# A change to a kernel

A Trainium2 kernel in raw Bass. Each change is traced through the code before it is run; then its result is given, and at the end why.

## The inputs

From the reference program:

~~~python
D_MODEL = 1024
BATCH = 1
SEQ = 1024
DEPTH = 1
DEC_BATCH = 8
DEC_SEQ = 8
PAST_LEN = 4096
PAGE_SIZE = 128
HEAD_DIM = 64
W_A = D_MODEL // 2
W_B = D_MODEL // 4
W_C = D_MODEL // 4
W_MIX = W_A + W_B + W_C
H_A = W_A // HEAD_DIM
KV_A = 2
REP_A = H_A // KV_A
Q_COLS = H_A * HEAD_DIM
KV_COLS = KV_A * HEAD_DIM
L_CMP = 32
SEL_BLOCK = 64
TOP_K = 16
N_LOCAL_FORCED = 2
FORCE_SCORE = 1.0e4
WINDOW = 512
WIN_QBLK = 128
SEL_QBLK = 64
CONV_B = 31
GN_GROUPS = 4
CONV_C = 4
LRU_BLOCKS = 4
LRU_BW = W_C // LRU_BLOCKS
LRU_C = 8.0
NUM_BUCKETS = 32
MAX_DISTANCE = 128
SM_SCALE = HEAD_DIM ** -0.5
EPS = 1e-6
NEG = -1e30
_SIZES = (Q_COLS, KV_COLS, KV_COLS, KV_COLS, KV_COLS, KV_COLS, KV_COLS, 3 * H_A, W_A, 2 * W_B, W_B, W_C, W_C)
D_IN = Q_COLS + 6 * KV_COLS + 3 * H_A + W_A + 3 * W_B + 2 * W_C
kernel_name = 'hymba_nsa_conformer_rglru_step'
~~~

The reference program's inputs, by name, type and shape:

~~~text
x_prompt: float32 [1, 1024, 1024]
x_sample: float32 [8, 8, 1024]
cache_cmp_k: float32 [1, 320, 128, 2, 64]
cache_cmp_v: float32 [1, 320, 128, 2, 64]
cache_sel_k: float32 [1, 320, 128, 2, 64]
cache_sel_v: float32 [1, 320, 128, 2, 64]
cache_win_k: float32 [1, 8, 512, 2, 64]
cache_win_v: float32 [1, 8, 512, 2, 64]
state_conv_b: float32 [1, 8, 30, 256]
state_conv_c: float32 [1, 8, 3, 256]
state_rglru: float32 [1, 8, 256]
page_table: int32 [8, 32]
rel_bias: float32 [32, 8]
g_pre: float32 [1, 1024]
g_post: float32 [1, 1024]
w_in: float32 [1, 1024, 3096]
w_out: float32 [1, 1024, 1024]
w_cmp_k: float32 [1, 32, 64]
w_cmp_v: float32 [1, 32, 64]
conv_b_w: float32 [1, 31, 256]
conv_b_b: float32 [1, 256]
gn_gain: float32 [1, 256]
gn_bias: float32 [1, 256]
w_pw_b: float32 [1, 256, 256]
conv_c_w: float32 [1, 4, 256]
conv_c_b: float32 [1, 256]
w_lru_a: float32 [1, 4, 64, 64]
b_lru_a: float32 [1, 256]
w_lru_x: float32 [1, 4, 64, 64]
b_lru_x: float32 [1, 256]
lru_lambda: float32 [1, 256]
~~~

## The kernel

This version passes the check below. Parts that the changes do not touch are left out, as marked.

~~~python
from contextlib import ExitStack
import numpy as np
import concourse.bass as bass
from concourse import mybir
F32 = mybir.dt.float32
I32 = mybir.dt.int32
ALU = mybir.AluOpType
ACT = mybir.ActivationFunctionType
X = mybir.AxisListType.X
P = 128
D = 1024
T = 1024
NB = 8
DS = 8
S = NB * DS
TOK = T + S
NT = T // P
KD = D // P
HD = 64
G = 2
R = 4
H = G * R
PAST = 4096
PAGE = 128
NPAGE = PAST // PAGE
WIN = 512
L_CMP = 32
SEL = 64
NBLK = PAST // SEL
NCB = PAST // L_CMP
# ... lines 31 to 36 left out
NEG = -1e30
FORCE = 1e4
Q = S
# ... lines 40 to 46 left out
GLU_V, GLU_G, XC, ZB, ZC, QT, KC, VC, KS, VS, KW, VW, ZA = 0, 2, 4, 6, 8, 10, 14, 15, 16, 17, 18, 19, 20
# ... lines 48 to 51 left out
PAR_AT, NPAR = columns(PAR_COLS)
CST_AT, NCST = columns(CST_COLS)
NEAR = 4
# ... lines 55 to 119 left out
    b2, g, t, r = row // Q, row // 32 % G, row // R % DS, row % R
    o = np.zeros((P, 4, 3, P), np.float32)
    for pr in range(4):
# ... lines 123 to 127 left out
def program(nc, dram, outs, scratch):
    with ExitStack() as ctx:
        def sb(name, shape, dt=F32):
            return ctx.enter_context(nc.sbuf_tensor(name, shape, dt))
        def sem(name):
            return ctx.enter_context(nc.semaphore(name))
# ... lines 134 to 142 left out
        FREE = at["proj"] + 6 * TOK
# ... lines 144 to 147 left out
        proj_flat = main("proj")
        proj = proj_flat.rearrange("p (c t) -> p c t", c=NPROJ)
# ... lines 150 to 154 left out
        par = sb("par", [P, NPAR])
# ... lines 156 to 161 left out
        ident = c_("ident")
        pages = sb("pages", [P, NB], I32)
        row16 = sb("row16", [P, NB], I32)
        row8 = sb("row8", [P, NB, 2], I32)
# ... lines 166 to 172 left out
        vcn = sb("vcn", [P, NB, P])
# ... lines 174 to 179 left out
        late = sb("late", [P, 1536])
# ... lines 181 to 191 left out
        def bank(b, n=1):
            return PS[:, 512 * b:512 * (b + n)]
# ... lines 194 to 215 left out
        SEM = {}
# ... lines 217 to 648 left out
        def pe_startup(pe):
            pe.wait_ge(ld_cst, 16)
            def turn(n):
                pe.wait_ge(x_scaled, n + 1)
                rows = P if n < NT else S
                for h in range(2):
                    m = 2 * n + h
                    if m >= 2:
                        pe.wait_ge(xt_done, m - 1)
                    for k in range(4):
                        kk = 4 * h + k
                        last = pe.transpose(bank(6 + m % 2)[:, k * P:k * P + rows], xn[0:rows, n, kk * P:(kk + 1) * P], ident[0:rows, 0:rows])
                    last.then_inc(x_turned, 1)
# ... lines 662 to 766 left out
        def carve(a, n):
            return MAIN[:, a:a + n]
# ... lines 769 to 784 left out
        kd = carve(0, 2 * PAST).rearrange("p (b n) -> p b n", b=2)
        vd = carve(X0, 2 * PAST).rearrange("p (b n) -> p b n", b=2)
        selectors = carve(at["proj"] + 2 * TOK, 4 * 3 * P)
        NEW = PAST
        NEW_W = PAST + 3 * DS
        SN = PAST + 4 * DS + WIN
# ... lines 791 to 800 stand in the diff
        kct = late[:, 0:NB * P]
# ... lines 802 to 809 stand in the diff
        kcb, vc4 = extb_flat[:, 64:128], extb_flat[:, 128:256]
        mc, lc, top8 = extc_flat[:, 0:64], extc_flat[:, 64:128], extc_flat[:, 128:144]
        vn = cwb
        halves = carve(a1 + 8016, 256)
        pair4 = halves.rearrange("p (a n) -> p a n", a=4)
        kcn_flat = kcn[:, :, :].rearrange("p b c -> p (b c)")
# ... lines 816 to 829 stand in the diff
            SEM[n] = sem(n)
        kd_ld, vd_ld, kw_ld, vw_ld, dp_sb, dv = [[sem(f"{n}{b}") for b in range(2)] for n in
                                                               "kd_ld vd_ld kw_ld vw_ld dp_sb dv".split()]
        xo_ld, y_st = [sem(f"xo_ld{b}") for b in range(3)], [sem(f"y_st{b}") for b in range(3)]
        def wait_projections(eng, i=NPROJ // 2):
            for s in range(2):
                eng.wait_ge(proj_sb[s], i)
        def pe_natural(pe):
            wait_projections(pe)
            for n in range(9):
                w = P if n < NT else S
# ... lines 841 to 846 left out
        def act_natural(act):
            for n in range(9):
# ... lines 849 to 851 left out
                act.activation(o, i, ACT.Copy).then_inc(SEM["nat_sb"], 1)
        def wait_natural(eng):
            eng.wait_ge(SEM["nat_sb"], 9)
        def sp_natural(sp):
            for k, key in enumerate(("win_k", "win_v")):
                sp.dma_start(outs[11 + 2 * k][0, :, 0:WIN - DS].rearrange("b w g d -> b w (g d)"), dram[key][:, DS:, :]).then_inc(out_done, 16)
            wait_natural(sp)
            for s, o in ((2, 2), (3, 4), (4, 6), (0, 8)):
                sp.dma_start(outs[o][0, 0].rearrange("(n p) g d -> p n (g d)", p=P), nat[:, s, 0:NT, :]).then_inc(SEM["nat_out"], 16)
                sp.dma_start(outs[o + 1][0].rearrange("b t g d -> (b t) (g d)"), nat[0:S, s, 8, :]).then_inc(SEM["nat_out"], 16)
            for s, o in ((5, 10), (1, 12)):
                sp.dma_start(outs[o][0, 0].rearrange("(n p) g d -> p n (g d)", p=P), nat[:, s, NT - WIN // P:NT, :]).then_inc(SEM["nat_out"], 16)
# ... lines 864 to 894 left out
        def act_prompt_values(act):
            posted(act, M_VC)
            act.activation(vct, mail_bank(M_VC)[:, 0:P], ACT.Copy).then_inc(taken[M_VC % 2], 1)
# ... lines 898 to 906 left out
        def dve_prompt_cmp(dve):
            dve.wait_ge(taken[(M_PC + 3) % 2], (M_PC + 3) // 2 + 1)
            rows = sc.rearrange("p (h n) -> p h n", n=32)
# ... lines 910 to 915 left out
            dve.tensor_tensor(rows, rows, spread(mc), ALU.subtract).then_inc(SEM["cmp_max"], 1)
        def dve_prompt_norm(dve):
            rows = sc.rearrange("p (h n) -> p h n", n=32)
# ... lines 919 to 964 left out
        def dve_decode_queries(dve):
# ... lines 966 to 968 left out
            for g in range(G):
                rows = slice(g * HD, (g + 1) * HD)
# ... lines 971 to 997 left out
        def dve_decode_scores(dve):
# ... lines 999 to 1005 left out
            bias = dec_bias[:, 0:NCB].rearrange("p (o n) -> p o n", o=1).to_broadcast([P, 4, P])
# ... lines 1007 to 1011 left out
        def dve_decode_norm(dve):
# ... lines 1013 to 1020 left out
            two = scd.rearrange("p a (n k) -> p a n k", k=2)
# ... lines 1022 to 1074 left out
        STEPS, TILE_STEPS, TILE_PARTS, PARTS = [], {}, {}, []
# ... lines 1076 to 1089 left out
        NS = len(STEPS)
# ... lines 1091 to 1099 left out
        SIDE = []
# ... lines 1101 to 1104 left out
        SIDE = sorted(SIDE, key=lambda x: (x[0], -x[1]))
# ... lines 1106 to 1120 left out
        def act_pairs(act):
# ... lines 1122 to 1128 left out
            def exp(k):
                i, c, br, k0, nk_, kind, r0, heads = STEPS[k]
                for g in range(G):
                    act.wait_ge(SEM["s_max"], 2 * k + g + 1)
                    for h in range(heads):
                        u = c * 8 + (r0 + h) * 2 + g
                        last = act.activation(prob[:, k % 2, g, h * nk_ * P:(h + 1) * nk_ * P], score_set(k, g)[:, h * nk_ * P:(h + 1) * nk_ * P],
                                              ACT.Exp, scale=-1.0, bias=peaks_p[:, i % 2, u:u + 1], accum_out=sums[:, i % 2, u:u + 1])
                    last.then_inc(SEM["p_sb"], 1)
# ... lines 1138 to 1148 left out
        def dve_pairs(dve):
            def peak(k):
                i, c, br, k0, nk_, kind, r0, heads = STEPS[k]
                n = width(k)
                dve.wait_ge(SEM["s_ps"], k + 1)
                for g in range(G):
                    s = score_set(k, g)[:, 0:n]
                    u0 = c * 8 + r0 * 2 + g
                    m = peaks_p[:, i % 2, u0:u0 + 2 * heads - 1:2]
                    h = 1 + g * R + r0
                    if heads == 1 and kind == "near":
                        if n == 512:
                            v = s.rearrange("p (a n) -> p a n", a=2)
                            dve.tensor_tensor_reduce(v, v, diag[:, 0:h + 1:h, :], 1.0, BIG, ALU.add, ALU.min, m).then_inc(SEM["s_max"], 1)
                        else:
                            dve.tensor_tensor(s[:, n - 2 * P:], s[:, n - 2 * P:], diag[:, h, :], ALU.add)
                            dve.drain()
                            dve.tensor_reduce(m, s, X, ALU.min).then_inc(SEM["s_max"], 1)
                    else:
                        v = s.rearrange("p (h n) -> p h n", h=heads)
                        if kind == "near":
                            dve.tensor_tensor(v, v, diag[:, h:h + heads, 2 * P - nk_ * P:], ALU.add)
                            dve.drain()
                        if kind == "edge":
                            dve.tensor_tensor(v, v, c_("winmask").rearrange("p (o n) -> p o n", o=1).to_broadcast([P, heads, P]), ALU.add)
                            dve.drain()
                        dve.tensor_reduce(m, v, X, ALU.min).then_inc(SEM["s_max"], 1)
# ... lines 1176 to 1182 left out
                dve.tensor_copy(oraw[:, i % 2, c, :], bank(6)).then_inc(SEM["o_sb2"], 1)
# ... lines 1184 to 1195 left out
            def weights(i):
                pk, gp, w, top = views(i)
                l = sums[:, i % 2, 0:8 * TILE_PARTS[i]]
                gate = gate_n[:, i, H:3 * H].rearrange("p (b g r) -> p b r g", b=2, g=G)
# ... lines 1200 to 1218 left out
            def side(m):
# ... lines 1220 to 1224 left out
                    dve.tensor_copy(oo[:, i % 2, :], bank(7)).then_inc(SEM["side_sb"], 1)
                else:
                    o = oraw[:, i % 2, c, :]
                    dve.tensor_tensor(o, o, bank(7), ALU.mult).then_inc(SEM["side_sb"], 1)
# ... lines 1229 to 1246 left out
        def pool_pairs(pool):
            pool.wait_ge(SEM["za_silu"], 2)
            added = 0
            for m, (at_, i, kind, c) in enumerate(SIDE):
                if kind == "weight":
                    pool.wait_ge(SEM["side_sb"], m + 1)
# ... lines 1253 to 1256 left out
                    if c == TILE_PARTS[i] - 1:
                        pool.wait_ge(SEM["mixing"], added)
                        z = proj[:, ZA:ZA + R, i * P:(i + 1) * P]
                        pool.tensor_tensor(z, oo[:, i % 2, :].rearrange("p (r q) -> p r q", r=R), z, ALU.mult).then_inc(SEM["oz"], 1)
        def pe_pairs(pe):
# ... lines 1262 to 1265 left out
            def scores(k):
                i, c, br, k0, nk_, kind, r0, heads = STEPS[k]
                if k >= 2:
                    pe.wait_ge(SEM["p_sb"], 2 * (k - 2) + 2)
                for h in range(heads):
                    for g in range(G):
                        rows = slice(g * HD, (g + 1) * HD)
                        last = pe.matmul(score_set(k, g)[:, h * nk_ * P:(h + 1) * nk_ * P], proj[rows, QT + r0 + h, i * P:(i + 1) * P],
                                         proj[rows, (KS, KW)[br], k0 * P:(k0 + nk_) * P], start=True, stop=True)
                last.then_inc(SEM["s_ps"], 1)
            def turn(k):
                for g in range(G):
                    pe.wait_ge(SEM["p_sb"], 2 * k + g + 1)
                    if k >= 1:
                        pe.wait_ge(SEM["t_sb"], 2 * (k - 1) + g + 1)
                    for e in range(width(k) // P):
                        last = pe.transpose(bank(4 + g)[:, e * P:(e + 1) * P], prob[:, k % 2, g, e * P:(e + 1) * P], ident)
                    last.then_inc(SEM["t_ps"], 1)
            def values(k):
                i, c, br, k0, nk_, kind, r0, heads = STEPS[k]
                if r0 == 0 and PART_NO[i, c] > 0:
                    pe.wait_ge(SEM["o_sb2"], PART_NO[i, c])
                for g in range(G):
                    pe.wait_ge(SEM["t_sb"], 2 * k + g + 1)
                for e in range(nk_):
                    for g in range(G):
                        p = probt[:, k % 2, g, 0:width(k)].rearrange("p (h e q) -> p h e q", h=heads, e=nk_)[:, :, e, :]
                        o = bank(6)[g * HD:(g + 1) * HD, r0 * P:(r0 + heads) * P].rearrange("p (h q) -> p h q", h=heads)
                        last = pe.matmul(o, nat[:, br, k0 + e, g * HD:(g + 1) * HD], p, start=(e == 0), stop=(e == nk_ - 1))
                last.then_inc(SEM["pv_ps"], 1)
            def side(m):
                at_, i, kind, c = SIDE[m]
                if m > 0:
                    pe.wait_ge(SEM["side_sb"], m)
# ... lines 1300 to 1312 left out
            for k in range(LAST + 1):
                if 1 <= k <= NS:
                    values(k - 1)
                for m, item in enumerate(SIDE):
                    if item[0] == k:
                        side(m)
                if k < NS:
                    turn(k)
# ... lines 1321 to 1531 stand in the diff
        gpost_s = late[:, D:D + 512]
        xo = carve(X0, 3 * D).rearrange("p (b n) -> p b n", b=3)
        yb = carve(X0 + 3 * D, 2 * D).rearrange("p (b n) -> p b n", b=2)
        junk = carve(X0 + 5 * D, 512)
# ... lines 1536 to 1538 left out
        def x_parts(m, out):
            n, b = OUT[m], m % 3
            if n < NT:
                full = (outs[0][0] if out else dram["x_prompt"])[n * P:(n + 1) * P, :]
                return [(xo[:, b, h * 512:(h + 1) * 512], full[:, h * 512:(h + 1) * 512]) for h in range(2)]
            full = outs[1].rearrange("b t d -> (b t) d") if out else dram["x_sample"]
            return [(xo[S * h:S * (h + 1), b, 0:512], full[:, h * 512:(h + 1) * 512]) for h in range(2)]
# ... lines 1546 to 1558 stand in the diff
                for h, (here, there) in enumerate(x_parts(m, True)):
                    if h < HALVES[m]:
                        sp.wait_ge(SEM["y_out"], DONE[m] + h + 1)
# ... lines 1562 to 1564 left out
                    for here, there in x_parts(m + 3, False):
                        sp.dma_start(here, there).then_inc(xo_ld[m % 3], 16)
            for b in range(3):
# ... lines 1568 to 1574 stand in the diff
                if n < NT:
                    for h in range(2):
                        for k in range(KD):
# ... lines 1578 to 1580 left out
                        if h == 0 and m > 0 and OUT[m - 1] == NT:
                            pe.wait_ge(SEM["y_sq"], DONE[m])
                            for o in range(2):
                                for a in range(2):
# ... lines 1585 to 1597 stand in the diff
                    act.drain()
                    sq = ssq[:, 0:1] if n == NT else ssq[:, 1 + 2 * (m % 2) + h:2 + 2 * (m % 2) + h]
                    act.activation(junk, bank(2 * (m % 2) + h), ACT.Square, accum_out=sq).then_inc(SEM["y_sq"], 1)
                act.wait_ge(SEM["y_ms"], m + 1)
                act.activation(rstd[:, m:m + 1], rstd[:, m:m + 1], ACT.Sqrt).then_inc(SEM["y_rt"], 1)
        def dve_output(dve):
            dve.wait_ge(SEM["ld_gp"], 48)
            for m, n in enumerate(OUT):
# ... lines 1606 to 1615 left out
                else:
                    one, two = ssq[:, 1 + 2 * (m % 2):2 + 2 * (m % 2)], ssq[:, 2 + 2 * (m % 2):3 + 2 * (m % 2)]
# ... lines 1618 to 1621 left out
                    dve.scalar_tensor_tensor(root, two, 1.0 / D, root, ALU.mult, ALU.add).then_inc(SEM["y_ms"], 1)
# ... lines 1623 to 1826 left out
def lay_out(i):
# ... lines 1828 to 1845 left out
    rows = np.concatenate([pair(0, r) for r in range(R)] + [np.arange(512, 1024)])
# ... lines 1847 to 1849 left out
    def blocks(w):
        o = np.zeros((P, 2, P), np.float32)
        for c in range(2):
            for h in range(2):
                o[h * HD:(h + 1) * HD, c, h * HD:(h + 1) * HD] = w[2 * c + h]
        return o.reshape(P, -1)
    par = dict(g_pre=i["g_pre"][0].reshape(KD, P).T, conv_b_b=per_channel(i["conv_b_b"][0]),
# ... lines 1857 to 1862 left out
    return {
# ... lines 1864 to 1872 left out
        "w_out": k_major(w_out[rows]),
        "g_post": i["g_post"],
        "rel_bias": i["rel_bias"],
        "pages": np.repeat(i["page_table"].T, PAGE // L_CMP, 0),
        "w_cmp_k": i["w_cmp_k"].reshape(1, -1), "w_cmp_v": i["w_cmp_v"].reshape(1, -1),
# ... lines 1878 to 1884 stand in the diff
_WIN_P, _WIN_S = (1, 1, WIN, G, HD), (1, NB, WIN, G, HD)
_OUTS = [(1, T, D), (NB, DS, D)] + [_KV_P, _KV_S] * 4 + [_WIN_P, _WIN_S] * 2 \
    + [(1, 1, CB_W - 1, 256), (1, NB, CB_W - 1, 256), (1, 1, CC_W - 1, 256), (1, NB, CC_W - 1, 256), (1, 1, 256), (1, NB, 256)]
def kernel(**inputs):
# ... lines 1889 to 1891 left out
    arrays, dram = {}, {}
    for name, a in lay_out({k: np.asarray(v) for k, v in inputs.items()}).items():
        a = np.ascontiguousarray(a)
        arrays[f"in_{name}_dram"] = a
        dram[name] = nc.dram_tensor(f"in_{name}_dram", a.shape, mybir.dt.from_np(a.dtype), kind="ExternalInput").ap()
# ... lines 1897 to 1902 left out
~~~

## The check

Each version is built for the chip and then run in the instruction-level simulator with its race detector on. The run must end, and the outputs must be finite and agree with the reference within bounds. A version can fail by a data race, a semaphore race, a deadlock, NaN or inf, wrong values, a read of memory that it has not written, or a refusal by the build. The simulator fills memory that was never written with NaN and refuses most reads of bytes that still belong to an earlier tile.

## Change 1, to the kernel above

~~~diff
--- before.py
+++ after.py
@@ -791,10 +791,7 @@
         sd = carve(X0 + 8192, SN)
         a2 = X0 + 8192 + SN
         ptd2 = carve(a2, 2 * 512).rearrange("p (b n) -> p b n", b=2)
-        qcur = carve(a2 + 1024, P)
-        pcur = carve(a2 + 1152, P)
-        kncur = carve(a2 + 1280, 2 * 2 * DS).rearrange("p (b k t) -> p b k t", b=2, k=2)
-        assert a2 + 1280 + 4 * DS <= FREE
+        assert a2 + 1024 <= FREE
         ktc = proj_flat[:, QT * TOK:QT * TOK + 2 * 1024].rearrange("p (a b n) -> p a b n", a=2, b=2)
         kw_d = diag[:, 0:4, :].rearrange("p h c -> p (h c)").rearrange("p (b n) -> p b n", b=2)
         vw_d = diag[:, 4:8, :].rearrange("p h c -> p (h c)").rearrange("p (b n) -> p b n", b=2)
@@ -802,8 +799,6 @@
         scd = late[:, NB * P:NB * P + 4 * P].rearrange("p (a n) -> p a n", a=4)
         extb_flat = ext_b[:, :, :, :].rearrange("p c b t -> p (c b t)")
         extc_flat = ext_c[:, :, :, :].rearrange("p c b t -> p (c b t)")
-        vccur = late[:, NB * P:NB * P + 2 * P]
-        vncur = late[:, NB * P + 2 * P:NB * P + 4 * P]
         ptd = extb_flat[:, 0:4 * P]
         gtmp = extb_flat[:, 512:512 + 12 * H].rearrange("p (a h) -> p a h", h=H)
         kcs = extb_flat[:, 0:64].rearrange("p (k n) -> p k n", k=2)
@@ -816,14 +811,15 @@
         qbd = kcn_flat[:, 0:NB * Q].rearrange("p (b q) -> p b q", b=NB)
         vnt = kcn_flat[:, NB * Q:NB * Q + NB * 2 * DS]
         mask2 = kcn_flat[:, 640:768]
-        osb = kcn_flat[:, 768:896]
+        osb, osb1 = kcn_flat[:, 768:896], kcn_flat[:, 896:960]
         gd = sb("gd", [P, 4, 3])
         sm = sb("sm", [P, 48])
+        sms = [sm[:, :], proj_flat[:, (QT + 3) * TOK:(QT + 3) * TOK + 48]]
         topk = kcn_flat[:, 896:968]
         names = """bc_done nat_ps nat_sb nat_out kc_ready vb_ready cmp_max cmp_exp cmp_p cmp_pt_ps cmp_pt kct_sb
             qbd_ready dc_sub dc_exp dc_pair dc_p ld_sel topk_done vnt_ready za_silu
             s_ps s_max p_sb t_ps t_sb pv_ps side_ps side_sb o_sb2 stat_gap stat_exp w_ready mixing oz
-            cur_ready cur_values kt_ps kt_sb dpair kused vused wkused wvused sd_ps sd_used mx_d ex_d dp_ps o_d o_sb ot_ps
+            kt_ps kt_sb dpair kused vused wkused wvused sd_ps sn_ps sd_used mx_sel mx_win ex_d dp_ps o_d o_sb ot_ps
             ld_gp ld_wo y_ps y_sq y_ms y_rt y_gain y_fold y_out""".split()
         for n in names:
             assert n not in SEM
@@ -1321,211 +1317,289 @@
                 if k + 2 < NS:
                     scores(k + 2)
         NC = PAST // 512
-        def pool_keys(pool, pr):
+        ROUNDS = 5
+        QUARTERS = [(b2, g, 32 * (2 * b2 + g)) for b2 in range(2) for g in range(G)]
+        def k_no(r, c):
+            return r * (NC + 1) + c
+        def p_no(p, c):
+            return p * (NC + 2) + c
+        def p_par(p, c):
+            return p * ((NC + 2) // 2) + c // 2
+        def after(r, c):
+            return (r, c + 1) if c < NC else (r + 1, 0)
+        def keys_bank(b2):
+            return bank(b2)
+        def turned_bank(c):
+            return bank(2 + c % 2)
+        def scores_bank(r, c):
+            return bank(4 + k_no(r, c) % 2)
+        def gather(p):
+            o = bank(6 + p % 2)
+            return o[:, 0:HD], o[:, HD:2 * HD], o[:, 2 * HD:3 * HD], o[:, 3 * HD:3 * HD + P], o[:, 3 * HD + P:3 * HD + P + 2 * DS]
+        EXPS = [(0, 512), (512, 1024), (1024, 2048), (2048, 3072), (3072, PAST + DS), (NEW_W, SN)]
+        EXP_SLOT = {0: 1, 1: 2, 3: 3, 5: 4, 7: 5}
+        EXP_OF = [1, 2, 3, 3, 4, 4, 5, 5, 6, 6]
+        def pool_keys(pool, pr, h):
             for b2 in range(2):
-                pool.indirect_dma_start(kd[:, b2, :], None, dram["sel_k"],
-                                        bass.IndirectOffsetOnAxis(row16[:, 2 * pr + b2:2 * pr + b2 + 1], 0)).then_inc(kd_ld[b2], 16)
-        def pool_values(pool, pr):
+                pool.indirect_dma_start(kd[:, b2, h * 2048:(h + 1) * 2048], None, dram["sel_k"],
+                                        bass.IndirectOffsetOnAxis(row8[:, 2 * pr + b2, h:h + 1], 0)).then_inc(kd_ld[b2], 16)
+        def pool_values(pool, pr, h):
             for b2 in range(2):
-                pool.indirect_dma_start(vd[:, b2, :], None, dram["sel_v"],
-                                        bass.IndirectOffsetOnAxis(row16[:, 2 * pr + b2:2 * pr + b2 + 1], 0)).then_inc(vd_ld[b2], 16)
+                pool.indirect_dma_start(vd[:, b2, h * 2048:(h + 1) * 2048], None, dram["sel_v"],
+                                        bass.IndirectOffsetOnAxis(row8[:, 2 * pr + b2, h:h + 1], 0)).then_inc(vd_ld[b2], 16)
         def pool_first_keys(pool):
             pool.wait_ge(taken[M_MASK % 2], M_MASK // 2 + 1)
             pool.wait_ge(SEM["cmp_pt_ps"], 1)
             pool.wait_ge(so_out, 16 * N_SO)
             pool.wait_ge(k_compressed, 2)
-            pool_keys(pool, 0)
+            for h in range(2):
+                pool_keys(pool, 0, h)
         def pool_decode(pool):
             pool.wait_ge(SEM["oz"], NT)
             pool.wait_ge(SEM["nat_out"], 16 * N_NAT)
-            pool_values(pool, 0)
-            for pr in range(1, 4):
-                pool.wait_ge(SEM["kused"], pr)
-                pool_keys(pool, pr)
-                pool.wait_ge(SEM["vused"], pr)
-                pool_values(pool, pr)
+            for h in range(2):
+                pool_values(pool, 0, h)
+            for rnd in range(4):
+                for h in range(2):
+                    if rnd < 3:
+                        pool.wait_ge(SEM["kused"], 2 * rnd + h + 1)
+                        pool_keys(pool, rnd + 1, h)
+                    if rnd >= 1:
+                        pool.wait_ge(SEM["vused"], 2 * (rnd - 1) + h + 1)
+                        pool_values(pool, rnd, h)
         def sp_decode(sp):
-            for pr in range(4):
-                for src, dst, ld, used in ((dram["win_k"], kw_d, kw_ld, "wkused"), (dram["win_v"], vw_d, vw_ld, "wvused")):
-                    if pr == 0:
-                        sp.wait_ge(SEM["oz"], NT)
-                    else:
-                        sp.wait_ge(SEM[used], pr + 1)
-                    for b2 in range(2):
-                        sp.dma_start(dst[:, b2, :], src[2 * pr + b2].rearrange("(p j) c -> p (j c)", p=P)).then_inc(ld[b2], 16)
-        PIECES = 4
-        def turned(eng, c, pr):
-            par = c % 2
-            eng.wait_ge(SEM["dp_ps"], pr * (NC + 2) + (c + 1))
-            if c >= 2:
-                eng.wait_ge(dv[par], pr * ((NC + 2) // 2) + c // 2)
-            rows, n = (P, 512) if c <= NC else (2 * DS, 2 * P)
-            o, i = ptd2[0:rows, par, 0:n], bank(4 + par)[0:rows, 0:n]
-            (eng.activation(o, i, ACT.Copy) if par == 0 else eng.tensor_copy(o, i)).then_inc(dp_sb[par], 1)
+            def window(pr, src, dst, ld):
+                for b2 in range(2):
+                    sp.dma_start(dst[:, b2, :], dram[src][2 * pr + b2].rearrange("(p j) c -> p (j c)", p=P)).then_inc(ld[b2], 16)
+            sp.wait_ge(SEM["oz"], NT)
+            window(0, "win_k", kw_d, kw_ld)
+            window(0, "win_v", vw_d, vw_ld)
+            for rnd in range(4):
+                if rnd < 3:
+                    sp.wait_ge(SEM["wkused"], rnd + 1)
+                    window(rnd + 1, "win_k", kw_d, kw_ld)
+                if rnd >= 1:
+                    sp.wait_ge(SEM["wvused"], rnd)
+                    window(rnd, "win_v", vw_d, vw_ld)
+        def turned(eng, p, c):
+            eng.wait_ge(SEM["dp_ps"], p_no(p, c) + 1)
+            n = p_par(p, c)
+            if n >= 1:
+                eng.wait_ge(dv[c % 2], n)
+            rows, w = (P, 512) if c <= NC else (2 * DS, 2 * P)
+            o, i = ptd2[0:rows, c % 2, 0:w], turned_bank(c)[0:rows, 0:w]
+            (eng.activation(o, i, ACT.Copy) if c % 2 == 0 else eng.tensor_copy(o, i)).then_inc(dp_sb[c % 2], 1)
         def act_decode(act):
-            act.wait_ge(SEM["dpair"], 1)
-            with act.Fori(0, 4) as pr:
-                act.wait_ge(SEM["wkused"], pr + 1)
-                act.activation(qcur, kcn_flat[:, bass.ds(pr * 2 * Q, 2 * Q)], ACT.Copy)
-                new = proj[:, KS:KW + 1:2, bass.ds(pr * 2 * DS + T, 2 * DS)]
-                act.activation(kncur, new.rearrange("p k (b t) -> p b k t", b=2), ACT.Copy)
-                act.drain().then_inc(SEM["cur_ready"], 1)
+            def keys(r, c):
+                act.wait_ge(SEM["kt_ps"], k_no(r, c) + 1)
+                if k_no(r, c) >= 2:
+                    act.wait_ge(SEM["sd_ps"], k_no(r, c) - 1)
+                act.activation(ktc[:, k_no(r, c) % 2].rearrange("p b n -> p (b n)"), bank(0, 2), ACT.Copy).then_inc(SEM["kt_sb"], 1)
+            def exp(p, n):
+                sm = sms[p % 2]
+                a, b = EXPS[n]
+                if n == 0:
+                    act.wait_ge(SEM["mx_sel"], p + 1)
+                if n == 5:
+                    act.wait_ge(SEM["mx_win"], p + 1)
+                act.activation(sd[:, a:b], sd[:, a:b], ACT.Exp, bias=sm[:, 40:41] if n < 5 else sm[:, 41:42],
+                               accum_out=sm[:, 28 + n:29 + n] if n < 5 else sm[:, 43:44]).then_inc(SEM["ex_d"], 1)
+            keys(0, 0)
+            act.wait_ge(SEM["oz"], NT)
+            for rnd in range(ROUNDS):
+                r, p = rnd, rnd - 1
                 for c in range(NC + 1):
-                    act.wait_ge(SEM["kt_ps"], pr * (NC + 1) + (c + 1))
-                    if c >= 2:
-                        act.wait_ge(SEM["sd_ps"], pr * (NC + 1) + (c - 1))
-                    act.activation(ktc[:, c % 2].rearrange("p b n -> p (b n)"), bank(2 + 2 * (c % 2), 2), ACT.Copy).then_inc(SEM["kt_sb"], 1)
-                act.wait_ge(SEM["wvused"], pr + 1)
-                act.activation(pcur, ptd[:, bass.ds(pr * P, P)], ACT.Copy)
-                act.activation(vccur, vcn_flat[:, bass.ds(pr * 2 * P, 2 * P)], ACT.Copy)
-                act.activation(vncur[0:2 * DS, :], vn[0:2 * DS, bass.ds(pr * 2 * P, 2 * P)], ACT.Copy).then_inc(SEM["cur_values"], 1)
-                act.wait_ge(SEM["mx_d"], pr + 1)
-                for n in range(PIECES):
-                    if n >= 2:
-                        turned(act, 2 * (n - 2), pr)
-                    a, b = n * PAST // PIECES, (n + 1) * PAST // PIECES + (DS if n == PIECES - 1 else 0)
-                    act.activation(sd[:, a:b], sd[:, a:b], ACT.Exp, bias=sm[:, 40:41], accum_out=sm[:, 28 + n:29 + n]).then_inc(SEM["ex_d"], 1)
-                act.activation(sd[:, NEW_W:], sd[:, NEW_W:], ACT.Exp, bias=sm[:, 41:42], accum_out=sm[:, 43:44]).then_inc(SEM["ex_d"], 1)
-                for c in range(2 * (PIECES - 2), NC + 2, 2):
-                    turned(act, c, pr)
+                    if p >= 0 and c in EXP_SLOT:
+                        exp(p, EXP_SLOT[c])
+                    if p >= 0 and c % 2 == 0:
+                        turned(act, p, c)
+                    if c == NC and r < 4:
+                        exp(r, 0)
+                    if after(r, c)[0] < 4:
+                        keys(*after(r, c))
         def dve_decode(dve):
-            dve.memset(sd[:, NEW + DS:NEW_W], 0.0)
-            dve.drain().then_inc(SEM["dpair"], 1)
             near = dec_bias[:, NCB:NCB + L_CMP * NEAR].rearrange("p (j e) -> p j e", e=NEAR)
             new = dec_bias[:, NCB + L_CMP * NEAR:NCB + L_CMP * NEAR + DS]
             win = dec_bias[:, NBIAS - WIN:]
-            peaks = sm[:, 16:16 + NC + 3]
-            with dve.Fori(0, 4) as pr:
+            def mask(r):
                 dve.tensor_copy(mask2.rearrange("p (n k) -> p n k", k=2),
-                                halves[:, bass.ds(pr * NBLK, NBLK)].rearrange("p (n o) -> p n o", o=1).to_broadcast([P, NBLK, 2]))
-                dve.drain()
-                for c in range(NC + 1):
-                    dve.wait_ge(SEM["sd_ps"], pr * (NC + 1) + (c + 1))
-                    s = bank(c % 2)
-                    if c < NC:
-                        v = s.rearrange("p (j k) -> p j k", j=4)
-                        e = v[:, :, P - NEAR:]
-                        dve.tensor_tensor(e, e, near[:, 4 * c:4 * c + 4, :], ALU.add)
-                        dve.drain()
-                        m = mask2.rearrange("p (o k) -> p o k", o=1).to_broadcast([P, 4, P])
-                        dve.tensor_tensor_reduce(sd[:, c * 512:(c + 1) * 512].rearrange("p (j k) -> p j k", j=4), v, m, 1.0, NEG,
-                                                 ALU.add, ALU.max, peaks[:, c:c + 1]).then_inc(SEM["sd_used"], 1)
-                    else:
-                        two = sd[:, NEW:NEW + 4 * DS].rearrange("p (k t) -> p k t", t=DS)[:, 0:4:3, :]
-                        dve.tensor_tensor(two, bank(7)[:, 0:2 * DS].rearrange("p (k t) -> p k t", k=2),
-                                          new.rearrange("p (o t) -> p o t", o=1).to_broadcast([P, 2, DS]), ALU.add)
-                        dve.tensor_tensor_reduce(sd[:, NEW_W + DS:], s, win, 1.0, NEG, ALU.add, ALU.max, peaks[:, NC + 2:NC + 3])
-                        dve.drain()
-                        dve.tensor_reduce(peaks[:, NC:NC + 2], two, X, ALU.max)
-                dve.drain()
-                dve.tensor_reduce(sm[:, 40:41], peaks[:, 0:NC + 1], X, ALU.max, negate=True)
-                dve.tensor_reduce(sm[:, 41:42], peaks[:, NC + 1:], X, ALU.max, negate=True)
-                dve.drain().then_inc(SEM["mx_d"], 1)
-                for c in range(1, NC + 2, 2):
-                    turned(dve, c, pr)
-                dve.tensor_reduce(sm[:, 42:43], sm[:, 28:28 + PIECES], X, ALU.add)
+                                halves[:, r * NBLK:(r + 1) * NBLK].rearrange("p (n o) -> p n o", o=1).to_broadcast([P, NBLK, 2]))
+                dve.drain()
+            def peak(r, c):
+                peaks = sms[r % 2][:, 16:16 + NC + 3]
+                dve.wait_ge(SEM["sd_ps"], k_no(r, c) + 1)
+                if r >= 1:
+                    dve.wait_ge(SEM["dp_ps"], p_no(r - 1, c) + 1)
+                s = scores_bank(r, c)
+                if c < NC:
+                    v = s.rearrange("p (j k) -> p j k", j=4)
+                    e = v[:, :, P - NEAR:]
+                    dve.tensor_tensor(e, e, near[:, 4 * c:4 * c + 4, :], ALU.add)
+                    dve.drain()
+                    m = mask2.rearrange("p (o k) -> p o k", o=1).to_broadcast([P, 4, P])
+                    dve.tensor_tensor_reduce(sd[:, c * 512:(c + 1) * 512].rearrange("p (j k) -> p j k", j=4), v, m, 1.0, NEG,
+                                             ALU.add, ALU.max, peaks[:, c:c + 1]).then_inc(SEM["sd_used"], 1)
+                else:
+                    dve.tensor_tensor_reduce(sd[:, NEW_W + DS:], s, win, 1.0, NEG, ALU.add, ALU.max, peaks[:, NC + 2:NC + 3]).then_inc(SEM["sd_used"], 1)
+                    dve.drain()
+                    dve.tensor_reduce(sms[r % 2][:, 41:42], peaks[:, NC + 1:], X, ALU.max, negate=True).then_inc(SEM["mx_win"], 1)
+            def new_tokens(r):
+                peaks = sms[r % 2][:, 16:16 + NC + 3]
+                dve.wait_ge(SEM["sn_ps"], r + 1)
+                if r >= 1:
+                    dve.wait_ge(SEM["dp_ps"], p_no(r - 1, NC + 1) + 1)
+                two = sd[:, NEW:NEW + 4 * DS].rearrange("p (k t) -> p k t", t=DS)[:, 0:4:3, :]
+                dve.tensor_tensor(two, gather(r)[4].rearrange("p (k t) -> p k t", k=2),
+                                  new.rearrange("p (o t) -> p o t", o=1).to_broadcast([P, 2, DS]), ALU.add)
+                dve.drain()
+                dve.tensor_reduce(peaks[:, NC:NC + 2], two, X, ALU.max)
+                dve.drain()
+                dve.tensor_reduce(sms[r % 2][:, 40:41], peaks[:, 0:NC + 1], X, ALU.max, negate=True).then_inc(SEM["mx_sel"], 1)
+            def finish(p):
+                sm = sms[p % 2]
+                pages, window, blocks = gather(p)[0:3]
+                dve.wait_ge(SEM["ex_d"], 6 * (p + 1))
+                dve.tensor_reduce(sm[:, 42:43], sm[:, 28:33], X, ALU.add)
                 dve.drain()
                 dve.reciprocal(sm[:, 42:44], sm[:, 42:44])
                 dve.drain()
-                dve.tensor_tensor(sm[:, 44:46], sm[:, 42:44], gd[:, bass.ds(pr, 1), 1:3].rearrange("p o b -> p (o b)"), ALU.mult)
-                dve.drain()
-                dve.wait_ge(SEM["o_d"], pr + 1)
-                dve.tensor_scalar(osb, bank(7)[:, P:2 * P], sm[:, 45:46], None, ALU.mult)
-                dve.drain()
-                dve.scalar_tensor_tensor(osb, bank(6)[:, 0:P], sm[:, 44:45], osb, ALU.mult, ALU.add)
-                dve.drain()
-                dve.tensor_tensor(osb, osb, bank(6)[:, P:2 * P], ALU.add).then_inc(SEM["o_sb"], 1)
-                dve.wait_ge(SEM["ot_ps"], pr + 1)
+                dve.tensor_tensor(sm[:, 44:46], sm[:, 42:44], gd[:, p, 1:3], ALU.mult)
+                dve.drain()
+                dve.wait_ge(SEM["o_d"], p + 1)
+                dve.tensor_scalar(osb1, window, sm[:, 45:46], None, ALU.mult)
+                dve.drain()
+                dve.scalar_tensor_tensor(osb1, pages, sm[:, 44:45], osb1, ALU.mult, ALU.add)
+                dve.drain()
+                dve.tensor_tensor(osb.rearrange("p (k d) -> p k d", k=2), osb1.rearrange("p (o d) -> p o d", o=1).to_broadcast([P, 2, HD]),
+                                  blocks.rearrange("p (o d) -> p o d", o=1).to_broadcast([P, 2, HD]), ALU.add).then_inc(SEM["o_sb"], 1)
+            def gate(p):
+                dve.wait_ge(SEM["ot_ps"], p + 1)
                 for g in range(G):
                     rows = slice(g * HD, (g + 1) * HD)
-                    o = bank(6)[rows, 2 * P:3 * P].rearrange("p (b g t r) -> p g r b t", b=2, g=G, r=R)[:, g]
-                    z = proj[rows, ZA:ZA + R, bass.ds(pr * 2 * DS + T, 2 * DS)].rearrange("p r (b t) -> p r b t", b=2)
-                    dve.tensor_tensor(z, o, z, ALU.mult)
-                dve.drain().then_inc(SEM["dpair"], 1)
+                    o = gather(p)[3][rows].rearrange("p (b g t r) -> p g r b t", b=2, g=G, r=R)[:, g]
+                    z = proj[rows, ZA:ZA + R, p * 2 * DS + T:(p + 1) * 2 * DS + T].rearrange("p r (b t) -> p r b t", b=2)
+                    last = dve.tensor_tensor(z, o, z, ALU.mult)
+                last.then_inc(SEM["dpair"], 1)
+            dve.wait_ge(SEM["oz"], NT)
+            dve.memset(sd[:, NEW + DS:NEW_W], 0.0)
+            for rnd in range(ROUNDS):
+                r, p = rnd, rnd - 1
+                if r < 4:
+                    mask(r)
+                for c in range(NC + 1):
+                    if p >= 0 and c % 2 == 1:
+                        turned(dve, p, c)
+                    if c == NC:
+                        if r < 4:
+                            new_tokens(r)
+                        if p >= 0:
+                            turned(dve, p, NC + 1)
+                    if c == 0 and p >= 1:
+                        finish(p - 1)
+                    if c == 3 and p >= 1:
+                        gate(p - 1)
+                    if r < 4:
+                        peak(r, c)
+            finish(3)
+            gate(3)
         def pe_decode(pe):
-            pe.wait_ge(SEM["oz"], NT)
-            pe.drain().then_inc(SEM["wkused"], 1)
-            pe.drain().then_inc(SEM["wvused"], 1)
-            with pe.Fori(0, 4) as pr:
-                def turn(c):
-                    if c == 0 or c == NC:
-                        for b2 in range(2):
-                            pe.wait_ge((kd_ld if c == 0 else kw_ld)[b2], pr * 16 + 16)
-                    if c >= 2:
-                        pe.wait_ge(SEM["kt_sb"], pr * (NC + 1) + (c - 1))
+            def keys(r, c):
+                if c in (0, NC // 2, NC):
                     for b2 in range(2):
-                        src = kd[:, b2, c * 512:(c + 1) * 512] if c < NC else kw_d[:, b2, :]
-                        for j in range(4):
-                            last = pe.transpose(bank(2 + 2 * (c % 2) + b2)[:, j * P:(j + 1) * P], src[:, j * P:(j + 1) * P], ident)
-                    last.then_inc(SEM["kt_ps"], 1)
-                def scores(c):
-                    if 2 <= c:
-                        pe.wait_ge(SEM["sd_used"], pr * NC + (c - 1))
-                    pe.wait_ge(SEM["kt_sb"], pr * (NC + 1) + (c + 1))
+                        pe.wait_ge(kw_ld[b2], 16 * r + 16) if c == NC else pe.wait_ge(kd_ld[b2], 32 * r + 16 * (c // (NC // 2)) + 16)
+                if k_no(r, c) >= 1:
+                    pe.wait_ge(SEM["kt_sb"], k_no(r, c))
+                for b2 in range(2):
+                    src = kd[:, b2, c * 512:(c + 1) * 512] if c < NC else kw_d[:, b2, :]
+                    for j in range(4):
+                        last = pe.transpose(keys_bank(b2)[:, j * P:(j + 1) * P], src[:, j * P:(j + 1) * P], ident)
+                last.then_inc(SEM["kt_ps"], 1)
+                if c in (NC // 2 - 1, NC - 1):
+                    pe.drain().then_inc(SEM["kused"], 1)
+                if c == NC:
+                    pe.drain().then_inc(SEM["wkused"], 1)
+            def scores(r, c):
+                if c == NC - 1:
+                    for b2, g, q in QUARTERS:
+                        last = pe.matmul(gather(r)[4][q:q + 32, :], qbd[:, 2 * r + b2, 32 * g:32 * (g + 1)],
+                                         proj[:, KS:KW + 1:2, (2 * r + b2) * DS + T:(2 * r + b2 + 1) * DS + T], start=True, stop=True)
+                    last.then_inc(SEM["sn_ps"], 1)
+                if k_no(r, c) >= 2:
+                    pe.wait_ge(SEM["sd_used"], k_no(r, c) - 1)
+                pe.wait_ge(SEM["kt_sb"], k_no(r, c) + 1)
+                for b2, g, q in QUARTERS:
+                    last = pe.matmul(scores_bank(r, c)[q:q + 32, :], qbd[:, 2 * r + b2, 32 * g:32 * (g + 1)], ktc[:, k_no(r, c) % 2, b2, :], start=True, stop=True)
+                last.then_inc(SEM["sd_ps"], 1)
+            def turn(p, c):
+                n = p_par(p, c)
+                if n >= 1:
+                    pe.wait_ge(dp_sb[c % 2], n)
+                pe.wait_ge(SEM["ex_d"], 6 * p + EXP_OF[c])
+                if c <= NC:
+                    a = c * 512 if c < NC else NEW_W + DS
+                    for j in range(4):
+                        last = pe.transpose(turned_bank(c)[:, j * P:(j + 1) * P], sd[:, a + j * P:a + (j + 1) * P], ident)
+                else:
+                    for k in range(2):
+                        last = pe.transpose(turned_bank(c)[0:2 * DS, k * P:(k + 1) * P], sd[:, NEW + 2 * DS * k:NEW + 2 * DS * (k + 1)], ident)
+                last.then_inc(SEM["dp_ps"], 1)
+            def blocks(p):
+                pe.wait_ge(SEM["mx_sel"], p + 1)
+                if p >= 2:
+                    pe.wait_ge(SEM["dpair"], p - 1)
+                for b2, g, q in QUARTERS:
+                    pe.matmul(gather(p)[2][q:q + 32, :], ptd[:, p * P + q:p * P + q + 32], vcn[:, 2 * p + b2, g * HD:(g + 1) * HD], start=True, stop=True)
+            def values(p, c):
+                pe.wait_ge(dp_sb[c % 2], p_par(p, c) + 1)
+                if c in (0, NC // 2, NC):
                     for b2 in range(2):
-                        last = pe.matmul(bank(c % 2)[Q * b2:Q * (b2 + 1), :], qcur[:, Q * b2:Q * (b2 + 1)], ktc[:, c % 2, b2, :], start=True, stop=True)
-                    last.then_inc(SEM["sd_ps"], 1)
-                turn(0)
-                turn(1)
-                pe.wait_ge(SEM["cur_ready"], pr + 1)
+                        pe.wait_ge(vw_ld[b2], 16 * p + 16) if c == NC else pe.wait_ge(vd_ld[b2], 32 * p + 16 * (c // (NC // 2)) + 16)
+                if c <= NC:
+                    for j in range(4):
+                        for b2, g, q in QUARTERS:
+                            v = vd[:, b2, (4 * c + j) * P:(4 * c + j + 1) * P] if c < NC else vw_d[:, b2, j * P:(j + 1) * P]
+                            last = pe.matmul(gather(p)[0 if c < NC else 1][q:q + 32, :], ptd2[:, c % 2, j * P + q:j * P + q + 32], v[:, g * HD:(g + 1) * HD],
+                                             start=(c in (0, NC) and j == 0), stop=False)
+                else:
+                    for k in range(2):
+                        for b2, g, q in QUARTERS:
+                            last = pe.matmul(gather(p)[k][q:q + 32, :], ptd2[0:2 * DS, c % 2, k * P + q:k * P + q + 32],
+                                             vn[0:2 * DS, (2 * p + b2) * P + g * HD:(2 * p + b2) * P + (g + 1) * HD], start=False, stop=True)
+                last.then_inc(dv[c % 2], 1)
+                if c in (NC // 2 - 1, NC - 1):
+                    pe.drain().then_inc(SEM["vused"], 1)
+                if c == NC:
+                    pe.drain().then_inc(SEM["wvused"], 1)
+                if c == NC + 1:
+                    pe.drain().then_inc(SEM["o_d"], 1)
+            def result(p):
+                pe.wait_ge(SEM["o_sb"], p + 1)
+                pe.transpose(gather(p)[3], osb, ident).then_inc(SEM["ot_ps"], 1)
+            pe.wait_ge(SEM["p_sb"], 2 * NS)
+            pe.wait_ge(SEM["t_sb"], 2 * NS)
+            pe.wait_ge(SEM["side_sb"], len(SIDE))
+            pe.wait_ge(SEM["o_sb2"], len(PARTS))
+            keys(0, 0)
+            for rnd in range(ROUNDS):
+                r, p = rnd, rnd - 1
                 for c in range(NC + 1):
-                    if c == NC:
-                        for b2 in range(2):
-                            pe.matmul(bank(7)[Q * b2:Q * (b2 + 1), 0:2 * DS], qcur[:, Q * b2:Q * (b2 + 1)], kncur[:, b2].rearrange("p k t -> p (k t)"), start=True, stop=True)
-                    scores(c)
-                    if c + 2 <= NC:
-                        turn(c + 2)
-                    if c == NC - 2:
-                        pe.drain().then_inc(SEM["kused"], 1)
-                pe.drain().then_inc(SEM["wkused"], 1)
-                def turn_p(c):
-                    if c >= 2:
-                        pe.wait_ge(dp_sb[c % 2], pr * ((NC + 2) // 2) + c // 2)
-                    if c <= NC:
-                        if c % 2 == 0:
-                            pe.wait_ge(SEM["ex_d"], pr * (PIECES + 1) + (c // 2 + 1))
-                        a = c * 512 if c < NC else NEW_W + DS
-                        for j in range(4):
-                            last = pe.transpose(bank(4 + c % 2)[:, j * P:(j + 1) * P], sd[:, a + j * P:a + (j + 1) * P], ident)
-                    else:
-                        for k in range(2):
-                            last = pe.transpose(bank(4 + c % 2)[0:2 * DS, k * P:(k + 1) * P], sd[:, NEW + 2 * DS * k:NEW + 2 * DS * (k + 1)], ident)
-                    last.then_inc(SEM["dp_ps"], 1)
-                selected = lambda b2: bank(6)[Q * b2:Q * (b2 + 1), 0:P]
-                window = lambda b2: bank(7)[Q * b2:Q * (b2 + 1), P:2 * P]
-                def values(c):
-                    pe.wait_ge(dp_sb[c % 2], pr * ((NC + 2) // 2) + (c // 2 + 1))
-                    if c in (0, NC):
-                        for b2 in range(2):
-                            pe.wait_ge((vd_ld if c == 0 else vw_ld)[b2], pr * 16 + 16)
-                    if c <= NC:
-                        for j in range(4):
-                            for b2 in range(2):
-                                o = selected(b2) if c < NC else window(b2)
-                                v = (vd[:, b2, c * 512:(c + 1) * 512] if c < NC else vw_d[:, b2, :])[:, j * P:(j + 1) * P]
-                                last = pe.matmul(o, ptd2[:, c % 2, j * P + Q * b2:j * P + Q * (b2 + 1)], v, start=(c in (0, NC) and j == 0), stop=False)
-                    else:
-                        for k, o in enumerate((selected, window)):
-                            for b2 in range(2):
-                                last = pe.matmul(o(b2), ptd2[0:2 * DS, c % 2, k * P + Q * b2:k * P + Q * (b2 + 1)],
-                                                 vncur[0:2 * DS, b2 * P:(b2 + 1) * P], start=False, stop=True)
-                    last.then_inc(dv[c % 2], 1)
-                pe.wait_ge(SEM["cur_values"], pr + 1)
-                for b2 in range(2):
-                    pe.matmul(bank(6)[Q * b2:Q * (b2 + 1), P:2 * P], pcur[:, Q * b2:Q * (b2 + 1)],
-                              vccur[:, b2 * P:(b2 + 1) * P], start=True, stop=True)
-                turn_p(0)
-                for c in range(NC + 2):
-                    if c <= NC:
-                        turn_p(c + 1)
-                    values(c)
-                    if c == NC - 1:
-                        pe.drain().then_inc(SEM["vused"], 1)
-                pe.drain().then_inc(SEM["wvused"], 1)
-                pe.drain().then_inc(SEM["o_d"], 1)
-                pe.wait_ge(SEM["o_sb"], pr + 1)
-                pe.transpose(bank(6)[:, 2 * P:3 * P], osb, ident).then_inc(SEM["ot_ps"], 1)
-        vcn_flat = vcn[:, :, :].rearrange("p b c -> p (b c)")
+                    if p >= 0:
+                        turn(p, c)
+                    if c == NC and p >= 0:
+                        turn(p, NC + 1)
+                    if after(r, c)[0] < 4:
+                        keys(*after(r, c))
+                    if c == 2 and p >= 1:
+                        result(p - 1)
+                    if r < 4:
+                        scores(r, c)
+                    if p >= 0:
+                        if c == 0:
+                            blocks(p)
+                        values(p, c)
+                        if c == NC:
+                            values(p, NC + 1)
+            result(3)
         MIX = [ZA, ZA + 1, ZA + 2, ZA + 3, ZB, ZB + 1, ZC, ZC + 1]
         wo = carve(0, KD * D).rearrange("p (k n) -> p k n", k=KD)
         gpost = late[:, 0:D]
@@ -1546,13 +1620,12 @@
         def sp_output(sp):
             sp.wait_ge(SEM["oz"], NT)
             sp.dma_start(gpost, dram["g_post"].to_broadcast([P, D])).then_inc(SEM["ld_gp"], 16)
-            sp.wait_ge(SEM["kused"], 4)
+            sp.wait_ge(SEM["kused"], 8)
             sp.dma_start(wo, dram["w_out"]).then_inc(SEM["ld_wo"], 16)
-            sp.wait_ge(SEM["vused"], 4)
+            sp.wait_ge(SEM["vused"], 8)
             for m in range(3):
                 for here, there in x_parts(m, False):
                     sp.dma_start(here, there).then_inc(xo_ld[m], 16)
-            sp.wait_ge(SEM["wvused"], 5)
             for h in range(2):
                 sp.dma_start(gpost_s[S * h:S * (h + 1), :], dram["g_post"][:, h * 512:(h + 1) * 512].to_broadcast([S, 512])).then_inc(SEM["ld_gp"], 16)
             for m in range(9):
@@ -1568,7 +1641,6 @@
                 sp.wait_ge(y_st[b], 96)
         def pe_output(pe):
             pe.wait_ge(SEM["ld_wo"], 16)
-            pe.wait_ge(SEM["dpair"], 5)
             for m, n in enumerate(OUT):
                 if m >= 2:
                     pe.wait_ge(SEM["y_gain"], DONE[m - 1])
@@ -1585,13 +1657,14 @@
                                     last = pe.matmul(bank(4)[S * o:S * (o + 1), 0:1], ident[:, S * a:S * (a + 1)], ssq[:, 0:1], start=(a == 0), stop=(a == 1))
                             last.then_inc(SEM["y_fold"], 1)
                 else:
+                    pe.wait_ge(SEM["dpair"], 4)
                     for k in range(KD):
                         for h in range(2):
                             last = pe.matmul(bank(2 * (m % 2))[S * h:S * (h + 1), :], proj[:, MIX[k], T:TOK], wo[:, k, h * 512:(h + 1) * 512],
                                              start=(k == 0), stop=(k == KD - 1))
                     last.then_inc(SEM["y_ps"], 1)
         def act_output(act):
-            act.wait_ge(SEM["vused"], 4)
+            act.wait_ge(SEM["vused"], 8)
             for m, n in enumerate(OUT):
                 for h in range(HALVES[m]):
                     act.wait_ge(SEM["y_ps"], DONE[m] + h + 1)
@@ -1878,7 +1951,7 @@
         "state_conv_b": i["state_conv_b"][0], "state_conv_c": i["state_conv_c"].reshape(NB * 3, 256),
         "state_rglru": i["state_rglru"][0],
         "cmp_k": pool(i["cache_cmp_k"], 16), "cmp_v": pool(i["cache_cmp_v"], 16),
-        "sel_k": pool(i["cache_sel_k"], 32), "sel_v": pool(i["cache_sel_v"], 32),
+        "sel_k": pool(i["cache_sel_k"], 16), "sel_v": pool(i["cache_sel_v"], 16),
         "win_k": i["cache_win_k"][0].reshape(NB, WIN, G * HD), "win_v": i["cache_win_v"][0].reshape(NB, WIN, G * HD),
     }
 _KV_P, _KV_S = (1, 1, T, G, HD), (1, NB, DS, G, HD)
~~~

### Trace

1. The diff, in its order.
   - Buffers: `qcur`, `pcur`, `kncur`, `vccur` and `vncur` go. `osb1` (`kcn_flat` 896:960) and a second `sm` in `proj_flat` at `(QT + 3) * TOK` arrive.
   - Semaphores: `cur_ready`, `cur_values` and `mx_d` go. `sn_ps`, `mx_sel` and `mx_win` arrive.
   - Banks: keys 0/1, turned probabilities 2/3, scores 4/5, and `gather(p)` in bank 6 + p%2.
   - Page loads are split into halves through `row8`, and `sel_k`/`sel_v` are pooled by 16.
   - The hardware loops become five unrolled rounds, with pair r's scores beside pair p=r-1's values.
   - The output stage waits for `kused`/`vused` 8 and `dpair` 4. The `wvused` 5 wait goes.
   - The host layout changes to match the half gathers.

2. Gather sizes. Each row is half of 32 tokens × 128 columns, so 2048 elements. The destination is `kd[:, b2, h * 2048:(h + 1) * 2048]`, which agrees. `row8` is `[P, NB, 2]`, and one `[P,1]` column is taken per call. Its contents are computed in lines left out. Keys wait `32 * r + 16 * (c // (NC // 2)) + 16`: r=0 c=0 gives 16, c=4 gives 32; r=3 c=4 gives 128. Each half adds 16, and half 0 of the next round waits `kused` 2*rnd+1. Can half 1's increments satisfy the wait for half 0 of the same pair? In steady state half 1 of a pair is issued after `kused` 2*rnd+2, which follows use of the preceding pair only. For pair 0 both halves are issued together on one semaphore. The Trainium skill's DMA page warns that two DMAs in flight sharing one semaphore can fill the count to 16 early, but also says SWDGE lets all 16 engines post +1. So `kd_ld >= 16` could in principle be met by a mixture of the two halves. This stays a possible semaphore race, dependent on how the checker models DMA completion. The same holds for `vd_ld`.

3. Key pipeline. `keys(0,0)` waits no `kt_sb`; `keys(0,1)` waits 1, `keys(2,4)` (k_no 22) waits 22, and `keys(3,8)` waits 35. Banks 0 and 1 are thus emptied before reuse. ACT waits `sd_ps >= k_no-1` before overwriting `ktc[k_no%2]`, which frees the slot used two earlier. Scores wait `sd_used >= k_no-1` before reusing bank 4 or 5. `sd_used` now also counts c=8, giving nine per pair. This closes.

4. Exponentials. `exp(r,0)` runs at c=8 of round r, then 1..5 at c=0,1,3,5,7 of the next round. Six increments occur per pair. `EXP_OF` c=3 is 3, covering 1024:2048; c=7 is 5, covering 3072:4104; c=8 and 9 are 6. Can `peak(r,c)` overwrite `sd` before its transpose? It waits `dp_ps >= p_no(r-1,c)+1`, so no. The new tokens wait for the transpose at NC+1. The zeroed gap NEW+8..NEW+24 is never rewritten, and the drain in `new_tokens(0)` precedes `mx_sel`. It closes.

5. Is there a wait cycle at c=8 of round 1 (r=1, p=0)? PE `turn(0,9)` needs `dp_sb[1] >= 4`, met by DVE `turned` c=7, and `ex_d >= 6`, met by ACT at c=7. DVE `new_tokens(1)` needs `sn_ps 2`, issued in `scores(1,7)`. ACT `exp(1,0)` needs `mx_sel 2`; then comes `keys(2,0)`. PE `keys(2,0)` needs `kt_sb 18`, given by ACT `keys(1,8)` at its c=7. `scores(1,8)` needs `sd_used 16`, from peak(1,6). No cycle. In round 4 no keys or scores remain; `finish(2)` needs `ex_d 18` and `o_d 3`, and both precede it.

6. Bank 6/7 sharing between engines. Does PE's `gather(r)[4]` write meet DVE's `gate(r-2)` read in the same bank? `scores(r,6)` already waited `sd_used >= 9r+5`, which means peak(r,4), and DVE issues `gate` before peak(r,3). `blocks(p)` waits `mx_sel p+1`, after `new_tokens(p)` has read. `finish(p)` waits `o_d`, on a drain. These are ordered.

7. Second statistics buffer. `(QT+3)*TOK` is 3264 past `QT*TOK` less nothing: 3*1088 = 3264, beyond `ktc`'s 2048. The prompt queries there were last read by pair scores, and DVE first writes it after `oz` and `sd_ps`. `osb1` lies over `topk`, whose earlier use is in omitted lines.

8. Accumulation inside one `gather(p)` bank. Regions: pages at columns 0:64, window 64:128, blocks 128:192, all in bank 6+p%2. Take p=0, quadrant q=0, bank 6.
   - `blocks(0)`: start=True, stop=True, complete.
   - `values(0,0)`, j=0: `start=(c in (0, NC) and j == 0)` is True. Bits are cleared and pages written. Blocks' data stays, and nothing more adds to it.
   - c=0 j=1..3 through c=7 j=3: start=False, so pages adds 31 more products.
   - c=8, j=0: start=True, on the window columns of the same bank and the same 32 partitions.

   Is the pages group closed by then? No: at c=9, k=0 still issues `pe.matmul(gather(p)[k][q:q + 32, :], ..., start=False, stop=True)` into pages. The PSUM page of the Trainium skill states that a first matmul clears the written bits of the whole 2 KiB bank over its quadrants. A later matmul without that flag overwrites where the bit is clear. So c=8 j=0 clears the bits of columns 0:64, and c=9 k=0 replaces the 32-product page sum by the new-token product alone. The window bits were set again by c=8, so k=1 adds correctly.

9. Could another quarter or bank rescue it? `QUARTERS` gives q=0,32,64,96; each quadrant receives its own start at c=8, so all four lose their bits. The removed code had `selected` in bank 6 and `window` in bank 7, so the second start did not touch the first group. The merge is new.

10. Effect. `finish` multiplies pages by `sm[:, 44:45]`, the gate over the denominator that still includes all exponentials from 0 to PAST+DS. The numerator has only the new tokens, so the selected branch loses its cached values. The result is finite, since every operand is written and the reciprocal is unchanged. It enters `osb`, then `z`, then the decode output for all 64 tokens.

11. Remaining places. The new-token score matmul has a `[128, 2, 8]` moving operand against a 16-column output; element counts agree, and whether the builder objects to the ranks is not shown. `wo` waits `kused 8`, `xo` waits `vused 8`, and `gpost_s` lies in `late` columns 1024:1536, no longer used by `vccur`/`vncur`. Decode output waits `dpair 4`, one per `gate`.

12. Ranking. The overwritten page sum is certain on every schedule, because all the matmuls are on PE in issue order. The shared load semaphore of step 2 is only possible. No deadlock or unwritten read was found. The forecast is finite, wrong decode outputs.

Verdict before the run: it gives wrong values (chance of passing: 7 in 100).

### Result

The version failed with a semaphore race.

~~~text
SemaphoreRace: PE (I-6959) waits for semaphore $229 kd_ld0 >= 16, which can be met by Pool (I-378) (incremented it to 16) and also by Pool (I-384) (incremented it to 32): on hardware the wait may pass after either.
~~~

## Trying a fix

Step 2 found it: `kd_ld0 >= 16` may be met by Pool (I-378) or by Pool (I-384), which takes it to 32. `vd_ld` has the same slip. One semaphore per half, counting both sequences, cures both. Step 8's cleared page sums need mending too.

~~~diff
--- before.py
+++ after.py
@@ -1343,9 +1343,9 @@
             for b2 in range(2):
                 pool.indirect_dma_start(kd[:, b2, h * 2048:(h + 1) * 2048], None, dram["sel_k"],
-                                        bass.IndirectOffsetOnAxis(row8[:, 2 * pr + b2, h:h + 1], 0)).then_inc(kd_ld[b2], 16)
+                                        bass.IndirectOffsetOnAxis(row8[:, 2 * pr + b2, h:h + 1], 0)).then_inc(kd_ld[h], 16)
         def pool_values(pool, pr, h):
             for b2 in range(2):
                 pool.indirect_dma_start(vd[:, b2, h * 2048:(h + 1) * 2048], None, dram["sel_v"],
-                                        bass.IndirectOffsetOnAxis(row8[:, 2 * pr + b2, h:h + 1], 0)).then_inc(vd_ld[b2], 16)
+                                        bass.IndirectOffsetOnAxis(row8[:, 2 * pr + b2, h:h + 1], 0)).then_inc(vd_ld[h], 16)
         def pool_first_keys(pool):
             pool.wait_ge(taken[M_MASK % 2], M_MASK // 2 + 1)
@@ -1505,7 +1505,9 @@
         def pe_decode(pe):
             def keys(r, c):
-                if c in (0, NC // 2, NC):
+                if c in (0, NC // 2):
+                    pe.wait_ge(kd_ld[c // (NC // 2)], 32 * r + 32)
+                if c == NC:
                     for b2 in range(2):
-                        pe.wait_ge(kw_ld[b2], 16 * r + 16) if c == NC else pe.wait_ge(kd_ld[b2], 32 * r + 16 * (c // (NC // 2)) + 16)
+                        pe.wait_ge(kw_ld[b2], 16 * r + 16)
                 if k_no(r, c) >= 1:
                     pe.wait_ge(SEM["kt_sb"], k_no(r, c))
@@ -1552,7 +1554,9 @@
             def values(p, c):
                 pe.wait_ge(dp_sb[c % 2], p_par(p, c) + 1)
-                if c in (0, NC // 2, NC):
+                if c in (0, NC // 2):
+                    pe.wait_ge(vd_ld[c // (NC // 2)], 32 * p + 32)
+                if c == NC:
                     for b2 in range(2):
-                        pe.wait_ge(vw_ld[b2], 16 * p + 16) if c == NC else pe.wait_ge(vd_ld[b2], 32 * p + 16 * (c // (NC // 2)) + 16)
+                        pe.wait_ge(vw_ld[b2], 16 * p + 16)
                 if c <= NC:
                     for j in range(4):
@@ -1560,5 +1564,5 @@
                             v = vd[:, b2, (4 * c + j) * P:(4 * c + j + 1) * P] if c < NC else vw_d[:, b2, j * P:(j + 1) * P]
                             last = pe.matmul(gather(p)[0 if c < NC else 1][q:q + 32, :], ptd2[:, c % 2, j * P + q:j * P + q + 32], v[:, g * HD:(g + 1) * HD],
-                                             start=(c in (0, NC) and j == 0), stop=False)
+                                             start=(c == 0 and j == 0), stop=False)
                 else:
                     for k in range(2):
~~~

Each wait now counts both gathers of its half, 32 per pair, and the next gathers on that semaphore follow `kused` or `vused`, hence the wait. No semaphore is added. The start at c=0 leaves the window columns' bits clear, so c=8 overwrites there and the page sums survive. The risks are a check on a matmul without start, and faults in omitted lines behind `row8` or `topk`. A pass is more likely than not. Chance of passing: 70 in 100.

The patched version stopped with an error in the simulator.

~~~text
RuntimeError: I-7483: start=False matmul into PS outside an open accumulation group in that PSUM bank (none started, already stopped, or the data belongs to another group): missing start=True?
~~~

### A second try, on top of the first

The load race is gone, but the first patch of the sums fell short. I-7483 is a `start=False` matmul outside an open group. With `start=(c == 0 and j == 0)` the pages and window of one bank 6 + p%2 share a group, while `values(p, NC + 1)` puts `stop=True` on both k=0 and k=1. Counting PE instructions on from `keys(0, 0)` leads to that call, not to c=8: likely k=0 stops the group and k=1 finds it stopped. The window needs its own start, which clears the bank's written bits, so the page group has to be complete first. The repair issues the k=0 matmuls ahead of the window and restores `start=(c in (0, NC) and j == 0)`. Moving the stop alone would leave two results in one group.

~~~diff
--- before.py
+++ after.py
@@ -1552,4 +1552,9 @@
                 for b2, g, q in QUARTERS:
                     pe.matmul(gather(p)[2][q:q + 32, :], ptd[:, p * P + q:p * P + q + 32], vcn[:, 2 * p + b2, g * HD:(g + 1) * HD], start=True, stop=True)
+            def new_values(p, k):
+                for b2, g, q in QUARTERS:
+                    last = pe.matmul(gather(p)[k][q:q + 32, :], ptd2[0:2 * DS, (NC + 1) % 2, k * P + q:k * P + q + 32],
+                                     vn[0:2 * DS, (2 * p + b2) * P + g * HD:(2 * p + b2) * P + (g + 1) * HD], start=False, stop=True)
+                return last
             def values(p, c):
                 pe.wait_ge(dp_sb[c % 2], p_par(p, c) + 1)
@@ -1559,4 +1564,7 @@
                     for b2 in range(2):
                         pe.wait_ge(vw_ld[b2], 16 * p + 16)
+                if c == NC:
+                    pe.wait_ge(dp_sb[(NC + 1) % 2], p_par(p, NC + 1) + 1)
+                    new_values(p, 0)
                 if c <= NC:
                     for j in range(4):
@@ -1564,10 +1572,7 @@
                             v = vd[:, b2, (4 * c + j) * P:(4 * c + j + 1) * P] if c < NC else vw_d[:, b2, j * P:(j + 1) * P]
                             last = pe.matmul(gather(p)[0 if c < NC else 1][q:q + 32, :], ptd2[:, c % 2, j * P + q:j * P + q + 32], v[:, g * HD:(g + 1) * HD],
-                                             start=(c == 0 and j == 0), stop=False)
+                                             start=(c in (0, NC) and j == 0), stop=False)
                 else:
-                    for k in range(2):
-                        for b2, g, q in QUARTERS:
-                            last = pe.matmul(gather(p)[k][q:q + 32, :], ptd2[0:2 * DS, c % 2, k * P + q:k * P + q + 32],
-                                             vn[0:2 * DS, (2 * p + b2) * P + g * HD:(2 * p + b2) * P + (g + 1) * HD], start=False, stop=True)
+                    last = new_values(p, 1)
                 last.then_inc(dv[c % 2], 1)
                 if c in (NC // 2 - 1, NC - 1):
~~~

Pages, then window, each run from one start to one stop in a bank, so the window's start clears bits that no page matmul needs any more. The earlier wait on `dp_sb[1]` needs only `turn(p, 9)`, already issued, and `dv[1]` from c=7, so no cycle arises; `dv[1]` still follows k=1, the last read of that slot. What remains is a fault in later rounds or in omitted lines, less likely than a pass. Chance of passing: 83 in 100.

The patched version passed the check.

The pass confirms the two patches together: the message's race and the group error are gone; no run tested the `vd_ld` lines or the reordering alone, and the patched version was not run on a chip. The fault is cured and half gathers stay. The window matmuls now also wait for `turned(p, 9)`. "needs only `turn(p, 9)`" is false: in rounds 1 to 3 DVE must first pass `new_tokens(r)`, whose `sn_ps` was already issued. "The window needs its own start" is false for the chip: by the PSUM rule the first try's single start at c=0 left the window's bits clear, so c=8 overwrote there and kept the page sums. What that try failed was the simulator's group check, and the reordering answers that check. That k=1 was the refused matmul remains inferred.

## Why change 1 failed

The rule behind the message, for DMAs that each add 16 to one semaphore: an increment that a wait does not count must be ordered after the wait or after the increments that the wait counts; ordered after neither, it can meet the wait in their place. The PE wait at `keys(0,0)` meant half 0 while both halves were in flight on one semaphore.

In the kernel before the change, one gather per b2 and pair covered all of `kd[:, b2, :]`, and the next waited for `kused`.

The second rule is for PSUM. By the Trainium skill's PSUM page a start clears the written bits of the whole bank over its quadrants, so a group in that bank and quadrant has to be complete before another one begins with a start; groups on disjoint columns may instead share the one start of the first matmul. Before the change the pages lay in bank 6 and the window in bank 7. The simulator, for a matmul under its group check, also refuses `start=False` outside an open group.

A chip could be harmed too: the Trainium skill's DMA page says engines finish independently, so a later DMA's completions can fill the count, and reports stale reads seen on trn2. For this kernel that is not run.

The trace in hindsight. Step 2 found the pair but left it as "a possible semaphore race, dependent on how the checker models DMA completion", and step 12 ranked it below wrong values because it is not certain on every schedule. The back-to-back issue, the shared semaphore and the wait for 16 were printed and enough. The wait also stands at the start of PE's decode, before any value is produced.

Step 2's steady-state sentence is true as written, but it does not make later pairs safe, and the step names only pair 0 as overlapping. `kused` 2r+2 comes before PE's wait for half 0 of pair r+1, so both halves of a later pair can be in flight together as well. Half 0 of pair r+1 is issued after `kused` 2r+1, when PE has not yet waited for half 1 of pair r at 32r+32, so those two can also overlap on one semaphore.

Step 8's fault is sound by the PSUM page: `start=True` at c=8 clears the bits of the pages columns, and the later k=0 matmul overwrites their sum. Its effect was not run, because the race stopped the first run and the first try had changed the start. The patched version issues `new_values(p, 0)` before the window's start, which closes the page group first.

To carry over. When one load is split into pieces that keep a shared semaphore, list for every intermediate threshold the DMAs that may be in flight at once; a wait that counts only some of them is a race even if the totals agree, unless the others are ordered after the wait or after those that it counts. When two accumulations move into one PSUM bank and quadrant, finish the first before a second start there. On the chip, disjoint columns may also share the first start, but the simulator's group check must then be met as well.
